# A change to a kernel

A Trainium2 kernel in raw Bass. Each change is traced through the code before it is run; then its result is given, and at the end why.

## The inputs

From the reference program:

~~~python
D_MODEL = 1024
BATCH = 1
SEQ = 256
DEPTH = 1
D_CONV = D_MODEL
CONV_WIDTH = 31
N_HEADS = 8
HEAD_DIM = 64
V_DIM = 2 * HEAD_DIM
ROT_DIM = HEAD_DIM // 4
ROPE_THETA = 500000.0
Q_BLOCK = 128
QK_W = N_HEADS * 2 * HEAD_DIM
V_W = N_HEADS * V_DIM
N_EXPERTS = 32
TOP_K = 4
D_FF = D_MODEL
SWIGLU_ALPHA = 1.702
SWIGLU_LIMIT = 7.0
EPS = 1e-6
IN_COLS = 2 * D_CONV + 2 * QK_W + V_W + 2 * D_MODEL
kernel_name = 'hybrid_conformer_diffattn_moe_block'
_drawn_inputs = setup_inputs
def setup_inputs(seed: int = 0) -> dict:
    key = jax.random.key(seed)
    ks = jax.random.split(key, 32)
    f32 = jnp.float32
    L = DEPTH
    def nrm(k, shape, scale):
        return jax.random.normal(k, shape, f32) * scale
    return {
        'x': nrm(ks[0], (BATCH, SEQ, D_MODEL), 1.0),
        'c': nrm(ks[1], (BATCH, D_MODEL), 1.0),
        'positions': (jnp.arange(SEQ, dtype=jnp.int32)[None, :]
                      + jax.random.randint(ks[2], (BATCH, 1), 0, 1024, dtype=jnp.int32)),
        'w_ada': nrm(ks[3], (L, D_MODEL, 6 * D_MODEL), 0.5 * D_MODEL ** -0.5),
        'b_ada': nrm(ks[4], (L, 6 * D_MODEL), 0.02),
        'norm1_g': 1.0 + nrm(ks[5], (L, D_MODEL), 0.1),
        'w_in': nrm(ks[6], (L, D_MODEL, IN_COLS), D_MODEL ** -0.5),
        'conv_w': nrm(ks[7], (L, CONV_WIDTH, D_CONV), CONV_WIDTH ** -0.5),
        'conv_b': nrm(ks[8], (L, D_CONV), 0.02),
        'conv_ln_g': 1.0 + nrm(ks[9], (L, D_CONV), 0.1),
        'conv_ln_b': nrm(ks[10], (L, D_CONV), 0.02),
        'w_conv_out': nrm(ks[11], (L, D_CONV, D_MODEL), D_CONV ** -0.5),
        'b_conv_out': nrm(ks[12], (L, D_MODEL), 0.02),
        'q_norm_g': 1.0 + nrm(ks[13], (L, HEAD_DIM), 0.1),
        'k_norm_g': 1.0 + nrm(ks[14], (L, HEAD_DIM), 0.1),
        'lambda_q1': nrm(ks[15], (L, HEAD_DIM), 0.1),
        'lambda_k1': nrm(ks[16], (L, HEAD_DIM), 0.1),
        'lambda_q2': nrm(ks[17], (L, HEAD_DIM), 0.1),
        'lambda_k2': nrm(ks[18], (L, HEAD_DIM), 0.1),
        'subln_g': 1.0 + nrm(ks[19], (L, V_DIM), 0.1),
        'w_attn_out': nrm(ks[20], (L, V_W, D_MODEL), V_W ** -0.5),
        'b_gate': nrm(ks[21], (L, 2 * D_MODEL), 0.02),
        'w_o': nrm(ks[22], (L, D_MODEL, D_MODEL), D_MODEL ** -0.5),
        'norm2_g': 1.0 + nrm(ks[23], (L, D_MODEL), 0.1),
        'w_router': nrm(ks[24], (L, D_MODEL, N_EXPERTS), D_MODEL ** -0.5),
        'b_router': nrm(ks[25], (L, N_EXPERTS), 0.01),
        'w_up': nrm(ks[26], (L, N_EXPERTS, D_MODEL, 2 * D_FF), D_MODEL ** -0.5),
        'b_up': nrm(ks[27], (L, N_EXPERTS, 2 * D_FF), 0.02),
        'w_down': nrm(ks[28], (L, N_EXPERTS, D_FF, D_MODEL), D_FF ** -0.5),
        'b_down': nrm(ks[29], (L, N_EXPERTS, D_MODEL), 0.02),
    }
def setup_inputs(seed=0):
    import zlib
    import numpy as np
    out = dict(_drawn_inputs(seed))
    spreads = {}
    factors = {'conv_b': 6.231,
     'conv_ln_g': 3.539,
     'conv_ln_b': 8.0,
     'b_conv_out': 6.887,
     'q_norm_g': 4.637,
     'k_norm_g': 5.349,
     'lambda_q1': 6.327,
     'lambda_k1': 8.0,
     'lambda_q2': 6.476,
     'lambda_k2': 8.0,
     'subln_g': 2.964,
     'b_gate': 8.0,
     'b_router': 4.571,
     'b_up': 8.0,
     'b_down': 8.0}
    for name, (base, spread) in spreads.items():
        noise = np.random.default_rng([zlib.crc32(name.encode()), seed]).standard_normal(out[name].shape)
        drawn = base * np.exp(spread * noise) if base else spread * noise
        out[name] = __import__('jax').numpy.asarray(drawn.astype(out[name].dtype))
    for name, factor in factors.items():
        out[name] = (out[name] * factor).astype(out[name].dtype)
    return out
~~~

## The kernel

This version passes the check below. Parts that the changes do not touch are left out, as marked.

~~~python
import math
from contextlib import ExitStack
import concourse.bass as bass
from concourse import mybir
F32 = mybir.dt.float32
BF16 = mybir.dt.bfloat16
I32 = mybir.dt.int32
U32 = mybir.dt.uint32
ALU = mybir.AluOpType
ACT = mybir.ActivationFunctionType
AX = mybir.AxisListType.X
P = 128
T = 256
TT = T // P
D = 1024
KD = D // P
NB = 512
HEADS = 8
HD = 64
VD = 128
ROT = 16
HALF = ROT // 2
THETA = 500000.0
TAPS = 31
PAD = TAPS - 1
EXPERTS = 32
TOPK = 4
SLOTS = 32
UCOLS = 64
GROUPS = P // SLOTS
CHUNKS = 6
EPS = 1e-6
PARTS = 5
MEAN_AT, VAR_AT = 2, 4
ALPHA = 1.702
LIMIT = 7.0
LAM_INIT = 0.2
SUBLN = 1.0 - LAM_INIT
BLOCKF = KD * NB
RING = 6
NSLOT = 11
GATE_SLOT, VALUE_SLOT, HEAD_SLOT, CONV_SLOT, SMALL_SLOT = 6, 7, 8, 9, 10
SLOT_ORDER = (0, VALUE_SLOT, 1, HEAD_SLOT, 2, 3, CONV_SLOT, GATE_SLOT, 4, 5, SMALL_SLOT)
MASKED = -1e30
ROUTED = 4096.0
TWO_PI = 6.283185307179586
TWO_PI_HI = 6.28125
TWO_PI_MID = 0.0019350051879882812
TWO_PI_LO = 3.0199159819567e-07
ROUND = 12582912.0
PI_F = 3.1415925
def build(nc, x, c, positions, w_ada, b_ada, norm1_g, w_in, conv_w, conv_b, conv_ln_g, conv_ln_b,
# ... lines 53 to 55 left out
    with ctx:
        def sb(name, shape, dt=F32):
            return ctx.enter_context(nc.sbuf_tensor(name, shape, dt))
        def sem(name):
            return ctx.enter_context(nc.semaphore(name))
        W = sb("weights", [P, NSLOT * BLOCKF])
        def slot(i, a=0, b=BLOCKF):
            return W[:, BLOCKF * i + a:BLOCKF * i + b]
# ... lines 64 to 68 left out
        unit_ends = sb("unit_ends", [1, EXPERTS], I32)
# ... lines 70 to 76 left out
        def small(shape, dt=F32):
            nonlocal carved
            size = math.prod(shape[1:])
            width = (size + 1) // 2 if dt == BF16 else size
            flat = W[0:shape[0], BLOCKF * SMALL_SLOT + carved:BLOCKF * SMALL_SLOT + carved + width]
            carved += width
            assert carved <= BLOCKF
            flat = flat if dt == F32 else flat.bitcast(dt)
            if len(shape) == 2:
                return flat
            names = "abc"[:len(shape) - 1]
            return flat.rearrange(f"p ({' '.join(names)}) -> p {' '.join(names)}", **dict(zip(names, shape[1:])))
# ... lines 89 to 148 left out
        identb = small([P, P], BF16)
        maskb = small([P, 3 * P], BF16)
# ... lines 151 to 191 left out
        routed = small([P, TT, EXPERTS], BF16)
        iota_e = small([P, UCOLS])
        iota_s = small([P, GROUPS, SLOTS])
        tri = small([EXPERTS, 2, 3, EXPERTS], BF16)
        m_col = small([EXPERTS, 2], BF16)
        ecol = small([3 * EXPERTS, 10])
        PS = [ctx.enter_context(nc.psum_tensor(f"bank{i}", [P, NB], F32)) for i in range(8)]
        UP, GX, DOWN, TR = PS[0], PS[1], PS[2], PS[3]
        Y = [[PS[4], PS[5]], [PS[6], PS[7]]]
        blk_full = [sem(f"blk_full{i}") for i in range(RING)]
        w_full = [sem(f"w_full{i}") for i in range(NSLOT)]
        chunk_used = [sem(f"chunk{j}_used") for j in range(CHUNKS)]
        in_c, in_x, in_rows, in_cols, in_small, in_bias, in_moe, in_rowsb, in_eb, in_rows2 = (
            sem(n) for n in ("in_c", "in_x", "in_rows", "in_cols", "in_small", "in_bias", "in_moe", "in_rowsb",
                             "in_eb", "in_rows2"))
        made = sem("constants_made")
        zeroed = sem("bias_rows_zeroed")
        c_ready, ada_done, xT_done = (sem(n) for n in ("c_ready", "ada_done", "xT_done"))
# ... lines 210 to 224 left out
        gate_ready, mixed, h_sq, h_rms, ws_ready, b2_done, pos0_ready = (
            sem(n) for n in ("gate_ready", "mixed", "h_sq", "h_rms", "ws_ready", "b2_done", "pos0_ready"))
        lg_ready, tw_ready, routed_ready, comb_ready, m_ready, oh_ready, units_ready = (
            sem(n) for n in ("lg_ready", "tw_ready", "routed_ready", "comb_ready", "m_ready",
                             "oh_ready", "units_ready"))
        mod_ready, ebias_ready, bias_step, conv_sum = (
            sem(n) for n in ("mod_ready", "ebias_ready", "bias_step", "conv_sum"))
# ... lines 232 to 235 left out
        UP_DONE, DOWN_DONE = chunk_used[3], chunk_used[5]
        out_left, out_right, stored, u_step = sem("out_left"), sem("out_right"), sem("stored"), sem("u_step")
        def block_of(w, col):
            return w[0, :, col:col + NB].rearrange("(k p) n -> p k n", p=P)
        def ada_block(col, i):
            return w_ada[0, :, col:col + 4 * NB].rearrange("(p k) n -> p k n", k=KD)[:, 2 * i:2 * i + 2, :]
        FIRST_ADA, FIRST_CONV = (0, 2, 3, 5), (1, 4)
# ... lines 243 to 262 left out
        SHIFT = (RING - len(blocks)) % RING
        def place(n):
            return (n + SHIFT) % RING
        def blk(n, k=KD):
            return W[:, place(n) * BLOCKF:(place(n) + 1) * BLOCKF].rearrange("p (k n) -> p k n", k=k)
        def first_ada(i, m):
            n, col = FIRST_ADA[i], D * m + T * i
            return (n, blk(n)[:, :, T * m:T * m + T], w_ada[0, :, col:col + T].rearrange("(p k) n -> p k n", k=KD))
        def first_conv(i):
            return blk(FIRST_CONV[i // 2], 8)[:, 4 * (i % 2):4 * (i % 2) + 4, :].rearrange("p (k h) n -> p k h n", h=2)
        def parts_of(n):
            return 0 if n in FIRST_CONV else 2 if n < CONV0 + 4 else 1
        loads_before = [sum(parts_of(m) for m in range(n + 1) if place(m) == place(n)) for n in range(len(blocks))]
        used = {}
        def used_by(n, use):
            used[n] = (bank_full[use % 4], use // 4 + 1)
        def chunk_slot(e, j):
            return (CHUNKS * e + j) % NSLOT
        def chunk_landed(e, j):
            return 16 * ((CHUNKS * e + j) // NSLOT + 1)
        def wslot(e, j):
            return slot(SLOT_ORDER[chunk_slot(e, j)])
        def up_chunk(e, g):
            return wslot(e, g).rearrange("p (r n) -> p r n", r=2)
        def down_chunk(e, h):
            return wslot(e, 4 + h).rearrange("p (g r n) -> p g r n", g=2, r=2)
        order = [("conv", i) for i in range(4, 8)]
        order += [("ada", 0)] + [("qk", i) for i in range(8)]
# ... lines 291 to 305 left out
        CONV_USE = use_of["conv", 4] - 4
        QK_USE = use_of["qk", 0]
        V_USE = [use_of["v", i] for i in range(4)]
        QKT_USE = use_of["qkT", 0]
        ADA_USE = [use_of["ada", 0], use_of["ada", 1]]
        YC_USE = [use_of["y_conv", i] for i in range(4)]
        OT_USE = use_of["oT", 0]
        YA_USE = use_of["y_attn", 0]
        MT_USE = use_of["mixT", 0]
        WO_USE = use_of["w_o", 0]
        M2T_USE = [use_of["mod2T", i] for i in range(2)]
        X1T_USE = [use_of["x1T", i] for i in range(4)]
        LGT_USE, LG_USE, RK_USE, GA_USE, END_USE, CT_USE, UN_USE = (
            use_of[n, 0] for n in ("lgT", "logits", "rank", "gather", "ends", "combT", "units"))
        assert GA_USE % 4 == 1
        MEAN_USE, VAR_USE = use_of["mean", 0], use_of["var", 0]
        def gate_use(h):
            return use_of["gate", h]
        def aT_use(h):
            return use_of["aT", h]
        def o_use(h):
            return use_of["o", h]
        for i in range(4):
            used[FIRST_ADA[i]] = (row_done, i + 1)
        for i in range(2):
            used[FIRST_CONV[i]] = ((quarter_done, 2), (lo_full, 4))[i]
        for i in range(3):
            for gi in range(2):
                used[ADA0[gi] + i] = (ada_done, 3 * gi + i + 1)
        for i in (2, 3):
            used_by(CONV0 + i, CONV_USE + 2 * i + 1)
        for i in range(4):
            used_by(QK0 + i, QK_USE + 2 * i + 1)
            used_by(GATE0 + i, gate_use(2 * i + 1))
        for i in range(2):
            used_by(ADA0[i] + 3, ADA_USE[i])
            used_by(V0 + i, V_USE[2 * i + 1])
            used_by(COUT0 + i, YC_USE[2 * i + 1])
            used_by(AOUT0 + i, YA_USE + 2 * i + 1)
            used_by(WO0 + i, WO_USE + 2 + i)
        def bank(use):
            return PS[use % 4]
        def conv_bank(k):
            return PS[4 + k] if k < 4 else bank(CONV_USE + k)
        def full(eng, use):
            eng.wait_ge(bank_full[use % 4], use // 4 + 1)
        def freed(eng, use):
            eng.wait_ge(bank_free[use % 4], use // 4 + 1)
        def fill(pe, use):
            if use >= 4:
                pe.wait_ge(bank_free[use % 4], use // 4)
        block = ctx.enter_context(nc.Block())
        @block.sync
        def _(sp):
            sp.dma_start(cT[:], c.rearrange("b (p k) -> p (b k)", k=KD)).then_inc(in_c, 16)
            sp.dma_start(x_tok[:], x[0].rearrange("(t p) d -> p t d", p=P)).then_inc(in_x, 16)
            for i in range(4):
                for m in range(2):
                    n, dst, src = first_ada(i, m)
                    sp.dma_start(dst, src).then_inc(blk_full[place(n)], 16)
                for h in range(2):
                    src = w_in[0, T * i:T * i + T, D * h:D * h + NB].rearrange("(k p) n -> p k n", p=P)
                    sp.dma_start(first_conv(i)[:, :, h, :], src).then_inc(conv_in[i], 16)
                if i == 0:
                    sp.wait_ge(zeroed, 1)
                    for m in range(2):
                        rows = b_ada[0, D * m:D * m + D].rearrange("(i j c) -> j i c", i=4, j=2)
                        dst = ada_bias[64 * m:64 * m + 64:32, 0, :].rearrange("j (i c) -> j i c", i=4)
                        sp.dma_start(dst, rows).then_inc(in_rows, 16)
            for n, src in enumerate(blocks):
                if n < RING:
                    continue
                sp.wait_ge(*used[n - RING])
                dst = blk(n, src.shape[1])
                for half in range(parts_of(n)):
                    pair = parts_of(n) == 2
                    sp.dma_start(dst[:, :, T * half:T * half + T] if pair else dst,
                                 src[:, :, half, :] if pair else src).then_inc(blk_full[place(n)], 16)
            def load_chunk(e, j):
                if j < 4:
                    src = w_up[0, e, 2 * P * j:2 * P * j + 2 * P, :].rearrange("(p r) n -> p (r n)", r=2)
                    dst = wslot(e, j)
                else:
                    src = w_down[0, e, NB * (j - 4):NB * (j - 4) + NB, :].rearrange("(g p r) n -> p g (r n)", g=2, r=2)
                    dst = wslot(e, j).rearrange("p (g n) -> p g n", g=2)
                sp.dma_start(dst, src).then_inc(w_full[chunk_slot(e, j)], 16)
            sp.wait_ge(*used[COUT0])
            load_chunk(0, 0)
            full(sp, OT_USE + 3)
            load_chunk(0, 1)
            sp.wait_ge(*used[COUT0 + 1])
            load_chunk(0, 2)
            sp.wait_ge(ebias_ready, 3 * PARTS)
            load_chunk(0, 3)
            for i in range(2):
                sp.wait_ge(*used[AOUT0 + i])
                load_chunk(0, 4 + i)
            full(sp, YA_USE + 3)
            load_chunk(1, 0)
            full(sp, MT_USE + 3)
            load_chunk(1, 1)
            for i in range(2):
                sp.wait_ge(*used[WO0 + i])
                load_chunk(1, 2 + i)
            sp.wait_ge(units_ready, 2)
            load_chunk(1, 4)
            for e in range(EXPERTS - 1):
                end = sp.value_load(unit_ends[0:1, e:e + 1], min_val=e + 1, max_val=UCOLS - 1)
                for j in range(CHUNKS):
                    n = CHUNKS * e + j + NSLOT
                    if n < CHUNKS * EXPERTS:
                        sp.wait_ge(chunk_used[j], end)
                        load_chunk(n // CHUNKS, n % CHUNKS)
            for tt in range(TT):
                for i, part_ready in enumerate((out_left, out_right)):
                    cs = slice(NB * i, NB * i + NB)
                    sp.wait_ge(part_ready, tt + 1)
                    sp.dma_start(out[0, tt * P:(tt + 1) * P, cs], x_tok[:, tt, cs]).then_inc(stored, 16)
            sp.wait_ge(stored, 16 * 2 * TT)
        @block.gpsimd
        def _(pool):
            g = nc.gpsimd
            n = 0
            def step(ins):
                nonlocal n
                n += 1
                ins.then_inc(made, 1)
                pool.wait_ge(made, n)
            step(g.memset(ones[:], 1.0))
            step(g.affine_select(out=ident[:], in_=ones[:], pattern=[[-1, P]], base=0, channel_multiplier=1,
                                 compare_op=ALU.is_equal, fill=0.0))
            step(g.tensor_copy(identb[:], ident[:]))
            step(g.memset(maskb[:], 0.0))
            for o in (0, 2 * P):
                step(g.affine_select(out=maskb[:, o:o + P], in_=maskb[:, o:o + P], pattern=[[-1, P]], base=0,
                                     channel_multiplier=1, compare_op=ALU.is_ge, fill=MASKED))
            step(g.memset(upper[:], 1.0))
            for tt in range(TT):
                step(g.affine_select(out=upper[:, tt, :], in_=upper[:, tt, :], pattern=[[1, T]], base=-P * tt,
                                     channel_multiplier=-1, compare_op=ALU.is_ge, fill=0.0))
                step(g.affine_select(out=upper[:, tt, :], in_=upper[:, tt, :], pattern=[[1, T]], base=-P * tt,
                                     channel_multiplier=-1, compare_op=ALU.not_equal, fill=ROUTED))
            step(g.memset(ones_b[:], 1.0))
            step(g.memset(down_b[:], -float(SLOTS)))
            step(g.tensor_tensor(esum[:], ident[:, 0:EXPERTS], ident[:, EXPERTS:2 * EXPERTS], ALU.add))
            for i in (2, 3):
                step(g.tensor_tensor(esum[:], esum[:], ident[:, EXPERTS * i:EXPERTS * i + EXPERTS], ALU.add))
            step(g.iota(thr[:], pattern=[[SLOTS, T // SLOTS]], base=0, channel_multiplier=0,
                        allow_small_or_imprecise_dtypes=True))
            step(g.memset(thr[:, 0:1], -1.0))
            step(g.memset(tri[:], 1.0))
# ... lines 457 to 460 left out
            for q in range(3):
                step(g.affine_select(out=bsel[32 * q:32 * q + 32, :, :], in_=bsel[32 * q:32 * q + 32, :, :],
                                     pattern=[[-1, 6], [0, P]], base=0, channel_multiplier=1,
                                     compare_op=ALU.is_equal, fill=0.0))
            step(g.iota(iota_e[:], pattern=[[1, UCOLS]], base=0, channel_multiplier=0,
                        allow_small_or_imprecise_dtypes=True))
            step(g.iota(iota_s[:], pattern=[[0, GROUPS], [1, SLOTS]], base=0, channel_multiplier=0,
                        allow_small_or_imprecise_dtypes=True))
            for j in range(HALF):
                step(g.memset(inv_f[:, j:j + 1], float(THETA ** (-2.0 * j / ROT))))
            step(g.memset(u_conv[:, :, 0:PAD], 0.0))
            pool.wait_ge(in_rowsb, 16 * 6)
            m = 0
            def part(ins, sem_, n):
                ins.then_inc(sem_, 1)
                pool.wait_ge(sem_, n)
            def parts(dst, src, rest, sem_, n):
                part(g.tensor_copy(dst[0:96, :], src[0:96, :]), sem_, n + 1)
                part(g.tensor_tensor(rest[0:96, :], src[0:96, :], dst[0:96, :], ALU.subtract), sem_, n + 2)
                for q in (1, 2):
                    rows = slice(32 * q, 32 * q + 32)
                    part(g.tensor_copy(dst[rows, :], rest[rows, :]), sem_, n + 2 + q)
                part(g.tensor_tensor(dst[64:96, :], rest[64:96, :], dst[64:96, :], ALU.subtract), sem_, n + PARTS)
            parts(bias_b, bias_f, bias_f, bias_step, 0)
            for gi in range(2):
                pool.wait_ge(bank_free[ADA_USE[gi] % 4], ADA_USE[gi] // 4 + 1)
            pool.wait_ge(sc_full, HEADS)
            for piece in range(3):
                src = b_up[0, :, D * piece:D * piece + D] if piece < 2 else b_down[0]
                dst = ebias[:, D * piece:D * piece + D]
                for q in range(3):
                    pool.dma_start(ebias_f[32 * q:32 * q + 32, :], src).then_inc(in_eb, 16)
                if piece == 0:
                    pool.wait_ge(swish_ready, KD)
                    for i in range(2):
                        for q in range(4):
                            pool.dma_start(gate1[32 * q:32 * q + 32, NB * i:NB * i + NB],
                                           modrow2[32 * i:32 * i + 32, 0, :]).then_inc(mod_ready, 16)
                        for q in range(2):
                            pool.dma_start(gate2[64 * i + 32 * q:64 * i + 32 * q + 32, :],
                                           modrow2[64 + 32 * i:96 + 32 * i, 1, :]).then_inc(mod_ready, 16)
                    pool.wait_ge(mod_ready, 16 * 12)
                pool.wait_ge(in_eb, 48 * (piece + 1))
                parts(dst, ebias_f, ebias_r, ebias_ready, PARTS * piece)
            pool.wait_ge(bank_full[LGT_USE % 4], LGT_USE // 4 + 1)
            g.memset(Cmb, 0.0).then_inc(cmb_ready, 1)
            g.memset(oe, 0.0).then_inc(oe_ready, 1)
        MADE = 1 + 1 + 1 + 1 + 2 + 1 + 2 * TT + 2 + 3 + 2 + (1 + 2) + (1 + 3) + 1 + 1 + HALF + 1
        @block.scalar
        def _(act_e):
            s = nc.scalar
            def load(dst, src, into):
                act_e.dma_start(dst, src).then_inc(into, 16)
            act_e.wait_ge(in_c, 16)
            s.activation(c_sig[:], cT[:], ACT.Sigmoid).then_inc(act_step, 1)
            act_e.wait_ge(zeroed, 1)
            taps_by_tile = conv_w[0].rearrange("w (k p) -> (w k) p", p=P)
            for a, b in ((0, P), (P, 2 * P - 16), (2 * P - 16, TAPS * KD)):
                load(convw_rows[a % P:a % P + b - a, a // P, :], taps_by_tile[a:b, :], in_cols)
            for i, w in enumerate((conv_b, conv_ln_g, conv_ln_b)):
                load(col_rows[8 * i:8 * i + 8, :], w[0].rearrange("(k p) -> k p", p=P), in_cols)
            load(col_rows[24:25, :], subln_g, in_cols)
            load(col_rows[32:40, :], norm1_g[0].rearrange("(k p) -> k p", p=P), in_cols)
            load(norm2_rows, norm2_g[0].rearrange("(k c) -> k c", c=T), in_cols)
            act_e.wait_ge(in_x, 16)
            for tt in range(TT):
                s.activation(buf_k[:, tt, :], x_tok[:, tt, :], ACT.Square, accum_out=ssq[:, tt:tt + 1]).then_inc(x_ssq, 1)
            act_e.wait_ge(x_ssq, TT)
            act_e.wait_ge(zeroed, 1)
            s.activation(rstd[:, 0:TT], ssq[:, 0:TT], ACT.Sqrt, scale=1.0 / D, bias=eps[:]).then_inc(x_ssq, 1)
            for i in range(4):
                act_e.wait_ge(xT_done, 1 + 2 * (i // 2))
                act_e.wait_ge(mod1_ready, i + 1)
                s.activation(h1T[:, 2 * i, :], PS[2][:, T * (i % 2):T * (i % 2) + T], ACT.Identity,
                             scale=mod1[:, 1, 2 * i:2 * i + 1], bias=mod1[:, 0, 2 * i:2 * i + 1]).then_inc(h1T_low, 1)
            for i, w in enumerate((lambda_q1, lambda_k1, lambda_q2, lambda_k2)):
                load(lam_in[:, i, :], w.to_broadcast([P, HD]), in_small)
            for i, w in enumerate((q_norm_g, k_norm_g)):
                load(qk_g[:, i, :], w.to_broadcast([P, HD]), in_small)
            for tt in range(TT):
                load(pos_i[:, tt:tt + 1], positions[0, tt * P:(tt + 1) * P].rearrange("(p o) -> p o", o=1), in_small)
            def glu_gate(k):
                if k < 4:
                    act_e.wait_ge(lo_full, k + 1)
                else:
                    full(act_e, CONV_USE + k)
                    act_e.wait_ge(lo_free, k - 3)
                s.activation(sg_conv[:, k % 4, :], conv_bank(k)[:, T:2 * T], ACT.Sigmoid).then_inc(glu_sig, 1)
            for k in range(5):
                glu_gate(k)
            for q in range(3):
                load(bias_f[32 * q:32 * q + 4, :], b_gate[0].rearrange("(i n) -> i n", n=NB), in_rowsb)
                load(bias_f[32 * q + 4:32 * q + 6, :], b_conv_out[0].rearrange("(i n) -> i n", n=NB), in_rowsb)
            load(br_b[:], b_router.to_broadcast([P, EXPERTS]), in_bias)
            load(wr.rearrange("p (k r) e -> p k (r e)", r=2),
                 w_router[0].rearrange("(k c r) e -> c k (r e)", k=4, r=2), in_moe)
            for gi in range(4):
                load(ada_bias[32 * gi:32 * gi + 32, 1:3, :],
                     b_ada[0:1, :].rearrange("o (g i n) -> o g i n", g=3, i=4)[:, 1:3, gi, :].to_broadcast([32, 2, NB]), in_rows2)
            glu_gate(5)
            act_e.wait_ge(rope_arg, 1)
# ... lines 562 to 579 left out
            for i in range(8):
                full(act_e, QKT_USE + i)
                dst = (qT if i < 4 else kT)[:, 2 * (i % 4):2 * (i % 4) + 2, :]
                s.copy(dst, bank(QKT_USE + i)[:, :].rearrange("p (h t) -> p h t", h=2)).then_inc(
                    bank_free[(QKT_USE + i) % 4], 1)
            def keep_aT(h):
                use = aT_use(h)
                full(act_e, use)
                s.copy(aT[:], bank(use)[:, 0:384]).then_inc(bank_free[use % 4], 1)
            def attended(h):
                use = o_use(h)
                full(act_e, use)
                for tt in range(TT):
                    s.activation(qk_junk[:, P * tt:P * tt + P], bank(use)[:, P * tt:P * tt + P], ACT.Square,
                                 accum_out=ssq[:, tt * 8 + h:tt * 8 + h + 1]).then_inc(o_ready, 1)
            for h in range(HEADS):
                par = h % 2
                act_e.wait_ge(s_max, h + 1)
                for part in range(2):
                    sc = PS[4 + 2 * par + part]
                    for blk_q, (a, b) in enumerate(((0, P), (P, 3 * P))):
                        at = 2 * blk_q + part
# ... lines 602 to 637 left out
            def square(tt, half):
                freed(act_e, WO_USE + 2 * tt + half)
                if tt or half:
                    act_e.wait_ge(h_sq, 2 * tt + half)
                s.activation(junk, x_tok[:, tt, NB * half:NB * half + NB], ACT.Square,
                             accum_out=h_ss[:, half, tt:tt + 1]).then_inc(h_sq, 1)
            def keep_x1T(i):
                tt, half = i // 2, i % 2
                full(act_e, X1T_USE[i])
                s.copy(x1T[:, 4 * half:4 * half + 4, P * tt:P * tt + P],
                       bank(X1T_USE[i])[:, :].rearrange("p (k t) -> p k t", k=4)).then_inc(bank_free[X1T_USE[i] % 4], 1)
# ... lines 649 to 668 left out
            s.copy(combT, bank(CT_USE)[0:EXPERTS, 0:T]).then_inc(bank_free[CT_USE % 4], 1)
            act_e.wait_ge(units_ready, 2)
            count = act_e.value_load(unit_ends[0:1, EXPERTS - 1:EXPERTS], min_val=EXPERTS, max_val=UCOLS - 1)
            with act_e.Fori(0, count) as u:
                act_e.wait_ge(glu_ready, u + 1)
# ... lines 674 to 683 left out
        def _(dve):
            v = nc.vector
            n = 0
            def step(ins):
                nonlocal n
                n += 1
                ins.then_inc(dve_step, 1)
                dve.wait_ge(dve_step, n)
# ... lines 692 to 696 left out
            v.tensor_tensor(c_act[:], c_sig[:].unsqueeze(2).to_broadcast([P, KD, 32]),
                            cT[:].unsqueeze(2).to_broadcast([P, KD, 32]), ALU.mult).then_inc(c_ready, 1)
            dve.wait_ge(x_ssq, TT + 1)
            step(v.reciprocal(rstd[:, 0:TT], rstd[:, 0:TT]))
# ... lines 701 to 722 left out
            def ada_row(gi):
                use = ADA_USE[gi]
                dve.wait_ge(in_rows2, 64)
                full(dve, use)
                v.tensor_tensor(modrow2[:, gi, :], bank(use)[:, :], ada_bias[:, 1 + gi, :], ALU.add).then_inc(bank_free[use % 4], 1)
            def glu_tile(k):
                dve.wait_ge(glu_sig, k + 1)
                v.tensor_tensor(u_conv[:, k, PAD:PAD + T], conv_bank(k)[:, 0:T], sg_conv[:, k % 4, :],
                                ALU.mult).then_inc(lo_free if k < 4 else bank_free[(CONV_USE + k) % 4], 1)
            def tap(k, w):
                at = KD * w + k
                return convw[:, at:at + 1]
            def conv(pair, w0, w1):
# ... lines 736 to 743 left out
                for w in range(w0, w1):
                    for k in tiles:
# ... lines 746 to 748 left out
                        else:
                            dve.wait_ge(dve_step, n if w == w0 or (w == TAPS - 1 and k == tiles[1]) else n - 1)
                            ins = v.scalar_tensor_tensor(acc, u_conv[:, k, w:w + T], tap(k, w), acc,
                                                         ALU.mult, ALU.add)
# ... lines 753 to 761 left out
            dve.wait_ge(in_small, 16 * 8)
            dve.wait_ge(made, MADE)
            step(v.tensor_copy(pos_f[:], pos_i[:]))
            ang = rope[:, 0, :, :]
# ... lines 766 to 801 left out
            for i in range(8):
# ... lines 803 to 810 left out
                v.tensor_tensor(dst, bank(use)[:, :].rearrange("p (g e) -> p g e", g=8),
                                qk_ss[:, 1, :].unsqueeze(2).to_broadcast([P, 8, HD]), ALU.mult).then_inc(bank_free[use % 4], 1)
                dve.wait_ge(bank_free[use % 4], use // 4 + 1)
                step(v.tensor_tensor(dst, dst, qk_g[:, which, :].unsqueeze(1).to_broadcast([P, 8, HD]), ALU.mult))
# ... lines 815 to 827 left out
            def columns(gi, first):
                return bank(M2T_USE[gi])[:, :].rearrange("p (h r q z) -> p q h r z", h=2, r=2, q=4)[:, first:first + 2, :, :, 0]
# ... lines 830 to 838 left out
            def keep_o(h):
                use = o_use(h)
                if h == 0:
                    full(dve, QKT_USE + 7)
                dve.wait_ge(o_ready, 2 * h + 2)
                v.tensor_copy(o_tok[:, :, VD * h:VD * h + VD],
                              bank(use)[:, 0:2 * VD].rearrange("p (t e) -> p t e", t=2)).then_inc(bank_free[use % 4], 1)
            def swish(k):
                dve.wait_ge(sw_sig, k + 1)
                step(v.tensor_scalar(conv_acc[:, k, :], conv_acc[:, k, :], cols[:, 8 + k:9 + k], cols[:, 16 + k:17 + k],
                                     ALU.mult, ALU.add))
                v.tensor_tensor(conv_acc[:, k, :], conv_acc[:, k, :], u_conv[:, k, 0:T], ALU.mult).then_inc(swish_ready, 1)
# ... lines 851 to 896 left out
            v.tensor_tensor(o_tok[:].rearrange("p t (h e) -> p (t h) e", h=HEADS),
                            o_tok[:].rearrange("p t (h e) -> p (t h) e", h=HEADS),
                            rstd[:].unsqueeze(2).to_broadcast([P, 16, VD]), ALU.mult).then_inc(on_ready, 1)
            dve.wait_ge(in_moe, 16)
            dve.wait_ge(in_bias, 16)
# ... lines 902 to 905 left out
            v.tensor_tensor(wr_sum[0:1, :], wr_sum[0:1, :], br_b[0:1, :], ALU.add).then_inc(ws_ready, 1)
            v.tensor_tensor(wr[:], wr[:], mod2[:, 1, :].unsqueeze(2).to_broadcast([P, KD, EXPERTS]), ALU.mult).then_inc(ws_ready, 1)
            dve.wait_ge(gate_ready, TT)
            for i in range(4):
# ... lines 910 to 921 left out
            def add_branch(tt, half):
                use = WO_USE + 2 * tt + half
                cs = slice(NB * half, NB * half + NB)
                full(dve, use)
                step(v.tensor_tensor(bank(use)[:, :], bank(use)[:, :], gate1[:, cs], ALU.mult))
                v.tensor_tensor(x_tok[:, tt, cs], x_tok[:, tt, cs], bank(use)[:, :], ALU.add).then_inc(bank_free[use % 4], 1)
# ... lines 928 to 955 left out
            places = (P, TT * TOPK, EXPERTS)
            step(v.tensor_tensor(comb4, iota_e[:, 0:EXPERTS].unsqueeze(1).to_broadcast(places),
                                 topn[:].unsqueeze(2).to_broadcast(places), ALU.is_equal))
            v.tensor_reduce(routed[:], comb4.rearrange("p (t k) e -> p t e k", t=TT), axis=AX,
                            op=ALU.max).then_inc(routed_ready, 1)
# ... lines 961 to 979 left out
            full(dve, END_USE)
            step(v.tensor_copy(unit_ends[:], bank(END_USE)[0:1, 32:32 + EXPERTS]))
            v.tensor_copy(ecol[:, 3:5], bank(END_USE)[0:3 * EXPERTS, 0:2]).then_inc(bank_free[END_USE % 4], 1)
            freed(dve, END_USE)
# ... lines 984 to 986 left out
            v.scalar_tensor_tensor(ubase, iota_e[e, :], ecol[e, 4:5], onehot[e, :], ALU.subtract, ALU.mult).then_inc(oh_ready, 1)
            v.tensor_copy(sel, onehot[:, 0:1].to_broadcast([3 * EXPERTS, SLOTS])).then_inc(sel_ready, 1)
            def apply_mod(link, at, done):
                seen = GX[:, T:2 * T].rearrange("p (r g s) -> p r g s", r=2, g=GROUPS)
                to = xgT.rearrange("p r (g s) -> p r g s", g=GROUPS)
                link(v.tensor_tensor(to, seen, xg_scale.unsqueeze(3).to_broadcast([P, 2, GROUPS, SLOTS]), ALU.mult), at)
                v.tensor_tensor(to, to, xg_shift.unsqueeze(3).to_broadcast([P, 2, GROUPS, SLOTS]), ALU.add).then_inc(done, 1)
            dve.wait_ge(xt_done, 1)
            apply_mod(lambda ins, at: step(ins), 0, xm_ready)
            full(dve, UN_USE)
            b = bank(UN_USE)
            v.tensor_copy(upos, b[:, 0:TT * UCOLS].rearrange("p (t u) -> p t u", t=TT)).then_inc(units_ready, 1)
            v.tensor_copy(uwt, b[:, 128:128 + TT * UCOLS].rearrange("p (t u) -> p t u", t=TT)).then_inc(units_ready, 1)
            dve.wait_ge(units_ready, 2)
            def make_pick(u):
                for tt in range(TT):
                    ins = v.tensor_scalar(pick[:, tt, :], place_s[:, 0, :], upos[:, tt, bass.ds(u, 1)], rstd2[:, tt:tt + 1],
                                          ALU.is_equal, ALU.mult)
                ins.then_inc(pick_ready, 1)
            def make_sel(u):
                v.tensor_copy(sel, onehot[:, bass.ds(u, 1)].to_broadcast([3 * EXPERTS, SLOTS])).then_inc(sel_ready, 1)
            count = dve.value_load(unit_ends[0:1, EXPERTS - 1:EXPERTS], min_val=EXPERTS, max_val=UCOLS - 1)
            PER_UNIT = 3
            with dve.Fori(0, count) as u:
                def link(ins, k):
                    ins.then_inc(u_step, 1)
                    dve.wait_ge(u_step, u * PER_UNIT + k)
# ... lines 1014 to 1038 left out
        def _(pe):
            t = nc.tensor
            def wait_block(n):
                pe.wait_ge(blk_full[place(n)], 16 * loads_before[n])
            def ada_rows(use, n0, i):
                wait_block(n0 + i)
                for k in (2 * i, 2 * i + 1):
                    for gi in range(4):
                        ins = t.matmul(bank(use)[32 * gi:32 * gi + 32, :], c_act[:, k, :], blk(n0 + i, 2)[:, k % 2, NB * gi:NB * gi + NB],
                                       start=(k == 0), stop=(k == KD - 1))
                ins.then_inc(*((ada_done, 1) if i < 3 else (bank_full[use % 4], 1)))
            def mod_row(i):
                if i:
                    pe.wait_ge(mod1_ready, i)
                wait_block(FIRST_ADA[i])
                for k in range(KD):
                    for gi in range(4):
                        ins = t.matmul(PS[0][32 * gi:32 * gi + 32, 0:P], c_act[:, k, :], blk(FIRST_ADA[i])[:, k, P * gi:P * gi + P],
                                       start=(k == 0), stop=(k == KD - 1))
                ins.then_inc(row_done, 1)
            def mod_col(i):
                pe.wait_ge(row_kept, i + 1)
                t.transpose(PS[0][:, P:2 * P], modrow[:, P * i:P * i + P], ident[:]).then_inc(col_done, 1)
            def turn_x(i):
                for odd in range(2):
                    for j in range(2):
                        k = 4 * i + 2 * j + odd
                        for tt in range(TT):
                            ins = t.transpose(PS[2 + odd][:, T * j + P * tt:T * j + P * tt + P], h1[:, tt, P * k:P * k + P], ident[:])
                    ins.then_inc(xT_done, 1)
            def conv_rows(i, tiles):
                for k in tiles:
                    for half in range(2):
                        for kk in range(2):
                            ins = t.matmul(PS[4 + k][:, T * half:T * half + T], first_conv(i)[:, kk, half, P * k:P * k + P],
                                           h1T[:, 2 * i + kk, :], start=False, stop=True,
                                           skip_group_check=True)
                    if i == 3:
                        ins.then_inc(lo_full, 1)
                    elif k == 3:
                        ins.then_inc(quarter_done, 1)
            pe.wait_ge(c_ready, 1)
            mod_row(0)
            pe.wait_ge(made, MADE)
            for k in range(4):
                t.matmul(PS[4 + k].rearrange("p (a c) -> p a c", a=4), identb[:],
                         maskb[:, P:2 * P].unsqueeze(1).to_broadcast([P, 4, P]), start=True, stop=True, skip_group_check=True)
            pe.wait_ge(xn_ready, TT)
            turn_x(0)
            pe.wait_ge(in_cols, 16 * 9)
            rest = TAPS * KD - P
            t.transpose(PS[1][:, 0:P], convw_rows[:, 0, :], ident[:])
            t.transpose(PS[1][:, P:P + rest], convw_rows[0:rest, 1, :], ident[0:rest, 0:rest])
            t.transpose(PS[1][:, T:T + 40], col_rows[:, :], ident[0:40, 0:40])
            for r in range(2):
                ins = t.transpose(PS[1][:, T + 40 + 4 * r:T + 44 + 4 * r], norm2_rows.rearrange("p (c r) -> p r c", r=2)[:, r, :],
                                  ident[0:4, 0:4])
            ins.then_inc(vec_done, 1)
            mod_col(0)
            for i in range(4):
                pe.wait_ge(h1T_low, i + 1)
                pe.wait_ge(h1T_high, i + 1)
                pe.wait_ge(conv_in[i], 32)
                conv_rows(i, (0, 1))
                if i == 1:
                    turn_x(1)
                if i < 3:
                    mod_row(i + 1)
                conv_rows(i, (2,))
                if i < 3:
                    mod_col(i + 1)
                conv_rows(i, (3,))
            for k in range(4, KD):
                use, n0 = CONV_USE + k, CONV0 + k // 2
                fill(pe, use)
                if k % 2 == 0:
                    wait_block(n0)
                for half in range(2):
# ... lines 1117 to 1121 left out
            def proj(use, lhsT, tt, n, bias=None):
                fill(pe, use)
                if bias is not None:
                    t.matmul(bank(use)[:, :], bsel[:, bias, :], bias_b[:], start=True, stop=False)
                for k in range(KD):
                    ins = t.matmul(bank(use)[:, :], lhsT[:, k, P * tt:P * tt + P], blk(n)[:, k, :],
                                   start=(k == 0 and bias is None), stop=(k == KD - 1))
                ins.then_inc(bank_full[use % 4], 1)
            fill(pe, ADA_USE[0])
# ... lines 1131 to 1139 left out
            def value(i):
                if i % 2 == 0:
                    wait_block(V0 + i // 2)
                proj(V_USE[i], h1T, i % 2, V0 + i // 2)
# ... lines 1144 to 1155 left out
            for i in range(8):
                use = QKT_USE + i
                fill(pe, use)
                src = (q_tok, k_tok)[i // 4]
                col = 2 * (i % 4)
                pe.wait_ge(qk_ready, 16 if i >= 4 else 8)
                for hh in range(2):
                    for tt in range(TT):
                        ins = t.transpose(bank(use)[:, T * hh + P * tt:T * hh + P * tt + P],
                                          src[:, tt, P * (col + hh):P * (col + hh) + P], ident[:])
                ins.then_inc(bank_full[use % 4], 1)
            for i in range(8):
                if i >= 4:
                    pe.wait_ge(bank_free[(QKT_USE + i) % 4], (QKT_USE + i) // 4 + 1)
            def turn(h):
                use = aT_use(h)
                fill(pe, use)
                pe.wait_ge(pa_ready, h + 1)
                for k in range(3):
                    ins = t.transpose(bank(use)[:, P * k:P * k + P], pa[:, P * k:P * k + P], ident[:])
                ins.then_inc(bank_full[use % 4], 1)
            def attend(h):
                use = aT_use(h)
                fill(pe, o_use(h))
                pe.wait_ge(bank_free[use % 4], use // 4 + 1)
                vh = v_tok[:, :, VD * h:VD * h + VD]
                use = o_use(h)
                o = bank(use)
                t.matmul(o[:, 0:VD], aT[:, 0:P], vh[:, 0, :], start=True, stop=True)
                t.matmul(o[:, VD:2 * VD], aT[:, P:2 * P], vh[:, 0, :], start=True, stop=False)
                t.matmul(o[:, VD:2 * VD], aT[:, 2 * P:3 * P], vh[:, 1, :], start=False, stop=True).then_inc(
                    bank_full[use % 4], 1)
            pe.wait_ge(bias_step, PARTS)
            pe.wait_ge(lo_free, 4)
            for h in range(HEADS):
# ... lines 1191 to 1193 left out
                for part in range(2):
                    t.matmul(PS[4 + 2 * par + part][:, 0:384], identb[:], maskb[:], start=True, stop=False)
                for blk_q, (a, b) in enumerate(((0, P), (P, 3 * P))):
                    for part in range(2):
                        rows = slice(HD * part, HD * part + HD)
                        ins = t.matmul(PS[4 + 2 * par + part][:, a:b], qT[rows, h, P * blk_q:P * blk_q + P], kT[rows, h, 0:b - a],
                                       start=False, stop=(blk_q == 1))
                ins.then_inc(sc_full, 1)
# ... lines 1202 to 1204 left out
                fill(pe, gate_use(h))
                t.matmul(bank(gate_use(h))[:, :], bsel[:, h // 2, :], bias_b[:], start=True, stop=False)
                for k in range(KD):
                    if h and k == KD // 2:
                        turn(h - 1)
                    ins = t.matmul(bank(gate_use(h))[:, :], h1T[:, k, P * par:P * par + P], blk(n)[:, k, :],
# ... lines 1211 to 1214 left out
                if h == MEAN_AT:
                    fill(pe, MEAN_USE)
                    pe.wait_ge(conv_sum, 1)
                    t.matmul(bank(MEAN_USE)[:, 0:T], ones[:], ln_std[:], start=True, stop=True).then_inc(
                        bank_full[MEAN_USE % 4], 1)
                if h == VAR_AT:
                    fill(pe, VAR_USE)
                    pe.wait_ge(conv_sum, 2)
                    t.matmul(bank(VAR_USE)[:, 0:T], ones[:], ln_std[:], start=True, stop=True).then_inc(
                        bank_full[VAR_USE % 4], 1)
            turn(HEADS - 1)
            attend(HEADS - 1)
            def conv_out(i):
                if i % 2 == 0:
                    wait_block(COUT0 + i // 2)
                proj(YC_USE[i], conv_acc, i % 2, COUT0 + i // 2, 4 + i // 2)
# ... lines 1231 to 1269 left out
            def turn_x1(i):
                use, tt, half = X1T_USE[i], i // 2, i % 2
                fill(pe, use)
                for j in range(4):
                    kk, r = 2 * half + j // 2, j % 2
                    ins = t.transpose(bank(use)[:, P * j:P * j + P],
                                      x_tok[:, tt, T * kk:T * kk + T].rearrange("p (c r) -> p r c", r=2)[:, r, :], ident[:])
                ins.then_inc(bank_full[use % 4], 1)
            def seed(tt, i):
                t.matmul(Y[tt][i][:, :], ident[:], x_tok[:, tt, NB * i:NB * i + NB], start=True, stop=True, skip_group_check=True)
# ... lines 1280 to 1291 left out
            fill(pe, RK_USE)
            t.matmul(bank(RK_USE)[:, T + EXPERTS:T + 2 * EXPERTS], ones[:], wr_sum[:], start=True, stop=True).then_inc(b2_done, 1)
            fill(pe, LG_USE)
            freed(pe, LGT_USE)
# ... lines 1296 to 1312 left out
            def gather():
                for tt in range(TT):
                    for g in range(GROUPS):
                        ins = t.matmul(GX[SLOTS * g:SLOTS * g + SLOTS, 0:T], pick[:, tt, :], x_tok[:, tt, T * g:T * g + T],
                                       start=(tt == 0), stop=(tt == TT - 1))
                ins.then_inc(gathered, 1)
            def transpose_halves(bank_, at, src):
                for r in range(2):
                    ins = t.transpose(bank_[:, at + P * r:at + P * r + P], src.rearrange("p (c r) -> p r c", r=2)[:, r, :], ident[:])
                return ins
            def combine(done=None):
                for tt in range(TT):
                    for i in range(2):
                        rows = slice(P // 2 * i, P // 2 * i + P // 2)
                        ins = t.matmul(Y[tt][i][:, :], Cmb[rows, P * tt:P * tt + P], oe[rows, :], start=False, stop=True,
                                       skip_group_check=True)
                        if done is not None:
                            ins.then_inc(done, 1)
            def bias_rows(bank_, groups, col):
                for n_, g in enumerate(groups):
                    t.matmul(bank_[SLOTS * g:SLOTS * g + SLOTS, :], sel, ebias[:, col + NB * n_:col + NB * n_ + NB],
                             start=True, stop=False)
# ... lines 1335 to 1343 left out
            t.matmul(bank(END_USE)[0:1, 32:32 + EXPERTS], m_col[:, 0:1], tri[:, 0, 0, :],
                     start=True, stop=True).then_inc(bank_full[END_USE % 4], 1)
            pe.wait_ge(xs_ready, 1)
            transpose_halves(GX, T, xg).then_inc(xt_done, 1)
# ... lines 1348 to 1365 left out
            pe.wait_ge(ebias_ready, 3 * PARTS)
            pe.wait_ge(units_ready, 2)
            def unit(e, u):
                pe.wait_ge(xm_ready, u + 1)
                pe.wait_ge(sel_ready, u + 1)
                bias_rows(UP, range(GROUPS), 0)
                for j in range(4):
                    w = up_chunk(e, j)
                    pe.wait_ge(w_full[chunk_slot(e, j)], chunk_landed(e, j))
                    for r in range(2):
                        for g in range(GROUPS):
                            ins = t.matmul(UP[SLOTS * g:SLOTS * g + SLOTS, :], xgT[:, r, SLOTS * j:SLOTS * j + SLOTS],
                                           w[:, r, NB * g:NB * g + NB], start=False, stop=(j == 3 and r == 1))
                    ins.then_inc(chunk_used[j], 1)
                pe.wait_ge(oe_ready, u + 1)
                pe.wait_ge(cmb_ready, u + 1)
# ... lines 1382 to 1393 left out
                for h in range(2):
                    w = down_chunk(e, h)
                    pe.wait_ge(w_full[chunk_slot(e, 4 + h)], chunk_landed(e, 4 + h))
                    for g in range(2):
                        at = SLOTS * (2 * h + g)
                        for i in range(2):
                            for r in range(2):
                                rows = slice(SLOTS * (2 * i + r), SLOTS * (2 * i + r) + SLOTS)
                                ins = t.matmul(DOWN[rows, :], actT[:, r, at:at + SLOTS], w[:, g, r, NB * i:NB * i + NB],
                                               start=(r == 1 and h == 0 and g == 0), stop=(h == 1 and g == 1))
                    ins.then_inc(chunk_used[4 + h], 1)
            begin = 0
            for e in range(EXPERTS):
# ... lines 1407 to 1414 left out
_INS = ['x', 'c', 'positions', 'w_ada', 'b_ada', 'norm1_g', 'w_in', 'conv_w', 'conv_b', 'conv_ln_g', 'conv_ln_b',
        'w_conv_out', 'b_conv_out', 'q_norm_g', 'k_norm_g', 'lambda_q1', 'lambda_k1', 'lambda_q2', 'lambda_k2',
        'subln_g', 'w_attn_out', 'b_gate', 'w_o', 'norm2_g', 'w_router', 'b_router', 'w_up', 'b_up', 'w_down', 'b_down']
def kernel(**inputs):
# ... lines 1419 to 1423 left out
    for name in _INS:
        a = _np.ascontiguousarray(inputs[name])
        arrays[f"in_{name}"] = a
        args.append(nc.dram_tensor(f"in_{name}", a.shape, mybir.dt.from_np(a.dtype), kind="ExternalInput").ap())
    args.append(nc.dram_tensor("out_0", (1, T, D), F32, kind="ExternalOutput").ap())
# ... lines 1429 to 1432 left out
~~~

## The check

Each version is built for the chip and then run in the instruction-level simulator with its race detector on. The run must end, and the outputs must be finite and agree with the reference within bounds. A version can fail by a data race, a semaphore race, a deadlock, NaN or inf, wrong values, a read of memory that it has not written, or a refusal by the build. The simulator fills memory that was never written with NaN and refuses most reads of bytes that still belong to an earlier tile.

## Change 1, to the kernel above

~~~diff
--- before.py
+++ after.py
@@ -354,6 +354,14 @@
         def fill(pe, use):
             if use >= 4:
                 pe.wait_ge(bank_free[use % 4], use // 4)
+        def load_chunk(queue, e, j):
+            if j < 4:
+                src = w_up[0, e, 2 * P * j:2 * P * j + 2 * P, :].rearrange("(p r) n -> p (r n)", r=2)
+                dst = wslot(e, j)
+            else:
+                src = w_down[0, e, NB * (j - 4):NB * (j - 4) + NB, :].rearrange("(g p r) n -> p g (r n)", g=2, r=2)
+                dst = wslot(e, j).rearrange("p (g n) -> p g n", g=2)
+            queue.dma_start(dst, src).then_inc(w_full[chunk_slot(e, j)], 16)
         block = ctx.enter_context(nc.Block())
         @block.sync
         def _(sp):
@@ -381,41 +389,31 @@
                     pair = parts_of(n) == 2
                     sp.dma_start(dst[:, :, T * half:T * half + T] if pair else dst,
                                  src[:, :, half, :] if pair else src).then_inc(blk_full[place(n)], 16)
-            def load_chunk(e, j):
-                if j < 4:
-                    src = w_up[0, e, 2 * P * j:2 * P * j + 2 * P, :].rearrange("(p r) n -> p (r n)", r=2)
-                    dst = wslot(e, j)
-                else:
-                    src = w_down[0, e, NB * (j - 4):NB * (j - 4) + NB, :].rearrange("(g p r) n -> p g (r n)", g=2, r=2)
-                    dst = wslot(e, j).rearrange("p (g n) -> p g n", g=2)
-                sp.dma_start(dst, src).then_inc(w_full[chunk_slot(e, j)], 16)
             sp.wait_ge(*used[COUT0])
-            load_chunk(0, 0)
+            load_chunk(sp, 0, 0)
             full(sp, OT_USE + 3)
-            load_chunk(0, 1)
+            load_chunk(sp, 0, 1)
             sp.wait_ge(*used[COUT0 + 1])
-            load_chunk(0, 2)
+            load_chunk(sp, 0, 2)
             sp.wait_ge(ebias_ready, 3 * PARTS)
-            load_chunk(0, 3)
+            load_chunk(sp, 0, 3)
             for i in range(2):
                 sp.wait_ge(*used[AOUT0 + i])
-                load_chunk(0, 4 + i)
+                load_chunk(sp, 0, 4 + i)
             full(sp, YA_USE + 3)
-            load_chunk(1, 0)
+            load_chunk(sp, 1, 0)
             full(sp, MT_USE + 3)
-            load_chunk(1, 1)
+            load_chunk(sp, 1, 1)
             for i in range(2):
                 sp.wait_ge(*used[WO0 + i])
-                load_chunk(1, 2 + i)
-            sp.wait_ge(units_ready, 2)
-            load_chunk(1, 4)
+                load_chunk(sp, 1, 2 + i)
             for e in range(EXPERTS - 1):
                 end = sp.value_load(unit_ends[0:1, e:e + 1], min_val=e + 1, max_val=UCOLS - 1)
                 for j in range(CHUNKS):
                     n = CHUNKS * e + j + NSLOT
-                    if n < CHUNKS * EXPERTS:
+                    if n < CHUNKS * EXPERTS and n % CHUNKS < 4:
                         sp.wait_ge(chunk_used[j], end)
-                        load_chunk(n // CHUNKS, n % CHUNKS)
+                        load_chunk(sp, n // CHUNKS, n % CHUNKS)
             for tt in range(TT):
                 for i, part_ready in enumerate((out_left, out_right)):
                     cs = slice(NB * i, NB * i + NB)
@@ -505,6 +503,15 @@
             pool.wait_ge(bank_full[LGT_USE % 4], LGT_USE // 4 + 1)
             g.memset(Cmb, 0.0).then_inc(cmb_ready, 1)
             g.memset(oe, 0.0).then_inc(oe_ready, 1)
+            pool.wait_ge(units_ready, 2)
+            load_chunk(g, 1, 4)
+            for e in range(EXPERTS - 1):
+                end = pool.value_load(unit_ends[0:1, e:e + 1], min_val=e + 1, max_val=UCOLS - 1)
+                for j in range(CHUNKS):
+                    n = CHUNKS * e + j + NSLOT
+                    if n < CHUNKS * EXPERTS and n % CHUNKS >= 4:
+                        pool.wait_ge(chunk_used[j], end)
+                        load_chunk(g, n // CHUNKS, n % CHUNKS)
         MADE = 1 + 1 + 1 + 1 + 2 + 1 + 2 * TT + 2 + 3 + 2 + (1 + 2) + (1 + 3) + 1 + 1 + HALF + 1
         @block.scalar
         def _(act_e):
~~~

### Trace

1. The hunks, in order.
   - Hunk 1 defines `load_chunk(queue, e, j)` at build scope. It has the same source and destination patterns and the same `w_full[chunk_slot(e, j)]` increment of 16, issued on `queue`.
   - Hunk 2, on the sync queue: the local `load_chunk` goes and nine calls gain `sp`. `sp.wait_ge(units_ready, 2)` and `load_chunk(1, 4)` are removed. The expert loop keeps only chunks with `n % CHUNKS < 4`.
   - Hunk 3, on Pool after the memsets of `Cmb` and `oe`: `pool.wait_ge(units_ready, 2)`, `load_chunk(g, 1, 4)`, then an expert loop with a `value_load` of `unit_ends` for chunks with `n % CHUNKS >= 4`.

2. Which queue loads what? In the loop, n = 6e + j + 11, so n % 6 = (j + 5) % 6. j = 0 gives 5 and j = 5 gives 4, both on Pool. j = 1, 2, 3, 4 give 0, 1, 2, 3, all on sync. At e = 0, Pool loads n = 11 (1,5) and n = 16 (2,4), while sync loads n = 12 to 15 (2,0) to (2,3). At e = 15, n runs 101 to 106: Pool has 101 (16,5) and 106 (17,4). At e = 30, n runs 191 to 196 and the limit is 192, so only n = 191 (31,5) remains, with j = 0, on Pool. Together with (1,4), n = 10, every chunk is loaded exactly once.

3. Can two queues adding to one `w_full` semaphore mix their counts? Slot 0 takes n = 0 on sync, 11 on Pool, 22 (3,4) on Pool, 33 (5,3) on sync. The page "DMA: Bandwidth & Descriptors" of the Trainium skill warns that two DMAs in flight on one semaphore can meet each other's wait. Here load 11 starts after `pool.wait_ge(chunk_used[0], end)`. PE's increment of `chunk_used[0]` comes from a matmul issued after `pe.wait_ge(w_full[chunk_slot(e, j)], chunk_landed(e, j))`, which is 16 for n = 0. The full 16 have therefore arrived before the next 16 begin. The same chain holds for 22 and 33, so at most one load per semaphore is in flight.

4. Does any slot get overwritten while it is read? Load n replaces chunk n - 11 = (e, j), and its queue waits for `chunk_used[j]` to reach `end`, the last unit of expert e. For n = 10 the slot is `SLOT_ORDER[10]`, the small slot that holds `upper`-like constants, `routed`, `iota_e` and `tri`. The guard `units_ready` at 2 moved to Pool with that load, so the old protection is kept. Pool's own last printed writes are the two memsets, whose carving lies in left-out lines; the load's guard on DVE and PE is the unchanged one. Whether `Cmb` or `oe` sits in that slot is not shown. PE needs both through `oe_ready` and `cmb_ready` inside the unit, so a place there would already have conflicted with the old load.

5. Can Pool and sync block each other? Pool waits on `chunk_used[0]` for (0,0), which sync loaded early. PE then reaches chunks 4 and 5 of expert 0, both loaded before the loop, and releases `chunk_used[5]`. PE's expert 1 needs n = 11, which depends on (0,0) only. Each load depends only on a chunk eleven places earlier, and each queue takes its loads in rising n. No cycle follows.

6. Operands: a DMA from `nc.gpsimd` between DRAM and SBUF with F32 on both sides needs no cast and no transpose, so SWDGE can take it. Existing code already issues DMAs on Pool. `slot`, `wslot` and `chunk_slot` are defined before the moved function's calls. Descriptors: up chunks are not moved, and a down chunk has contiguous runs of `(r n)`, 2 × 1024 floats, two per partition. That is small.

7. Now each printed reader of `unit_ends`. Its printed writer is DVE: `full(dve, END_USE)` then `step(v.tensor_copy(unit_ends[:], bank(END_USE)[0:1, 32:32 + EXPERTS]))`. `step` waits for the copy itself, and only later come the two `then_inc(units_ready, 1)`. A wait for `units_ready` at 2 therefore orders a reader after the write. Pool has that wait before its `value_load`. The scalar engine has `act_e.wait_ge(units_ready, 2)` before its own. DVE is the writer.

8. Sync: which wait stands before `end = sp.value_load(unit_ends[0:1, e:e + 1], ...)` at e = 0? The deleted lines held `sp.wait_ge(units_ready, 2)`. That wait looked like part of the (1,4) load, but it also covered this read. What precedes the read now is `sp.wait_ge(*used[WO0 + 1])` and `load_chunk(sp, 1, 3)`. `used[WO0 + 1]` is (`bank_full` of use WO_USE + 3), the completion of the last `w_o` projection. Nothing there waits for END_USE or for any DVE step after it.

9. Is the writer perhaps ordered before that by another path? The write depends on the bank of END_USE, which PE fills by `t.matmul(bank(END_USE)[0:1, 32:32 + EXPERTS], m_col[:, 0:1], tri[:, 0, 0, :], ...)`. Ahead of it come the routing results of DVE, the logits, the x1T transposes and `add_branch`. `add_branch(1, 1)` itself starts with `full(dve, use)` on WO_USE + 3, the very event that releases sync. So the write is a long chain downstream of the event sync waits for. Sync only issues one DMA in between, and issuing does not block. The read comes far earlier than the write.

10. What does the read return? `unit_ends` is its own SBUF tensor, `[1, EXPERTS]` I32, and no printed line writes it earlier; lines 692 to 696 and others are left out and are not guessed at. The read meets bytes that were never written, filled with the simulator's NaN pattern. As an integer that pattern lies outside min_val = 1 to max_val = 63. Were the read accepted anyway, the later DVE write would be a write unordered with sync's read; a huge value in `end` would hold sync at `sp.wait_ge(chunk_used[1], end)` for ever. A small value would let a load overwrite a slot still in use.

11. Other places: the final stores on sync wait for `out_left` and `out_right`, unchanged. The later `value_load` calls at e = 1 and up follow only `chunk_used` waits that depend on the bad `end`, so they do not mend the first one.

12. Weighing: the split over two queues, the shared `w_full` counts and the slot reuse all hold. The fault is the lost `units_ready` wait on sync. It shows three faces: a never-written read, an unordered read and write of `unit_ends`, and a hang. The first is met in time at the `value_load`, well before DVE's write could expose the race. The forecast is a failure by reading unwritten memory, with a reported data race as the nearest alternative.

Verdict before the run: it reads memory that it has not written, or goes out of bounds (chance of passing: 3 in 100).

### Result

The version read memory that it had not written, or went out of bounds.

~~~text
RuntimeError: Attempt to read data for sbuf tensor unit_ends (id: 12) accessed memory that's uninitialized
~~~

## Trying a fix

Step 8 found this fault: the message names `unit_ends`, the tensor of sync's first `sp.value_load`, which lost `sp.wait_ge(units_ready, 2)` in hunk 2. A repair must put that wait back ahead of sync's expert loop, while load (1,4) stays on Pool behind Pool's own wait.

~~~diff
--- before.py
+++ after.py
@@ -408,4 +408,5 @@
                 sp.wait_ge(*used[WO0 + i])
                 load_chunk(sp, 1, 2 + i)
+            sp.wait_ge(units_ready, 2)
             for e in range(EXPERTS - 1):
                 end = sp.value_load(unit_ends[0:1, e:e + 1], min_val=e + 1, max_val=UCOLS - 1)
~~~

The restored wait puts DVE's copy into `unit_ends` before every read on sync, and `units_ready` rises without help from sync, so no cycle arises. Pool's read has its own wait. What remains is the split itself, not yet run: down chunks through Pool's software descriptors, `load_chunk` called with `g` rather than `pool`, and `w_full` semaphores fed from two queues, whose counts are ordered through `chunk_used`. These look sound, though the first fault may hide a refusal. Chance of passing: 82 in 100.

The patched version stopped with an error in the simulator.

~~~text
RuntimeError: Attempt to update semaphore #106 w_full0 in software dma but it must start at 0 and instead its value is 16
~~~

### A second try, on top of the first

The first fault is gone: the `unit_ends` message no longer appears, and one it hid now shows. The message says that a software DMA met `w_full0` at 16 where it must start at 0. `load_chunk(sp, 0, 0)` uses `w_full[0]` and brings it to 16. Pool's load of n = 11, chunk (1,5), has slot 11 % 11 = 0 and adds to the same semaphore through `load_chunk(g, ...)`. Steps 3 and 6 checked counts and operands, not this rule; the page "DMA: Bandwidth & Descriptors" of the Trainium skill asks for a dedicated semaphore that is 0 at its first DMA use. Hunk 3 set it off, and other slots repeat the mix. Pool's loads need semaphores of their own, and `chunk_landed` must count per queue. Four serve, by chunk kind and expert parity.

~~~diff
--- before.py
+++ after.py
@@ -201,4 +201,5 @@
         blk_full = [sem(f"blk_full{i}") for i in range(RING)]
         w_full = [sem(f"w_full{i}") for i in range(NSLOT)]
+        w_full_pool = [sem(f"w_full_pool{i}") for i in range(4)]
         chunk_used = [sem(f"chunk{j}_used") for j in range(CHUNKS)]
         in_c, in_x, in_rows, in_cols, in_small, in_bias, in_moe, in_rowsb, in_eb, in_rows2 = (
@@ -280,5 +281,14 @@
             return (CHUNKS * e + j) % NSLOT
         def chunk_landed(e, j):
-            return 16 * ((CHUNKS * e + j) // NSLOT + 1)
+            n = CHUNKS * e + j
+            if chunk_by_pool(n):
+                return 16 * ((e + 1) // 2)
+            return 16 * sum(not chunk_by_pool(m) for m in range(n % NSLOT, n + 1, NSLOT))
+        def chunk_by_pool(n):
+            return n >= CHUNKS and n % CHUNKS >= 4
+        def chunk_full(e, j):
+            if chunk_by_pool(CHUNKS * e + j):
+                return w_full_pool[2 * (j - 4) + e % 2]
+            return w_full[chunk_slot(e, j)]
         def wslot(e, j):
             return slot(SLOT_ORDER[chunk_slot(e, j)])
@@ -362,5 +372,5 @@
                 src = w_down[0, e, NB * (j - 4):NB * (j - 4) + NB, :].rearrange("(g p r) n -> p g (r n)", g=2, r=2)
                 dst = wslot(e, j).rearrange("p (g n) -> p g n", g=2)
-            queue.dma_start(dst, src).then_inc(w_full[chunk_slot(e, j)], 16)
+            queue.dma_start(dst, src).then_inc(chunk_full(e, j), 16)
         block = ctx.enter_context(nc.Block())
         @block.sync
@@ -1402,5 +1412,5 @@
                 for h in range(2):
                     w = down_chunk(e, h)
-                    pe.wait_ge(w_full[chunk_slot(e, 4 + h)], chunk_landed(e, 4 + h))
+                    pe.wait_ge(chunk_full(e, 4 + h), chunk_landed(e, 4 + h))
                     for g in range(2):
                         at = SLOTS * (2 * h + g)
~~~

Each semaphore now has one queue and starts at 0. On Pool's, loads lie 12 chunks apart: (e+2,4) waits for the use of (e,5), and (e+2,5) for that of (e+1,0), both after PE's wait for the earlier load. Sync's counts skip Pool's loads; n = 21 gives 16 on `w_full[10]`. Risks are the semaphore total, which rises by four, a left-out user of `w_full`, and a further rule for software DMAs. None looks likely. Chance of passing: 84 in 100.

The patched version passed the check.

The run confirms both repairs together, though not on a chip; none tested the semaphore patch alone. It cures the fault and keeps the two-queue split. It gives up one shared `w_full` semaphore per slot, spends four more, and keeps Pool's and sync's waits for `units_ready`. The first try's "`units_ready` rises without help from sync" is too wide: PE first needs blocks that sync loaded earlier; only later sync loads are not needed. Its "These look sound" fell to `w_full0`.

## Why change 1 failed

Two rules decide the case. The first comes from the code and the skill: engines run independently and are ordered only by semaphores. Before the change, sync's wait in front of the (1,4) load also stood before the first `value_load`, and `step` had waited for DVE's copy before either `units_ready` increment.

The second was hidden by the first: a semaphore must still be 0 when a software DMA first adds to it, as the message says of `w_full0`, which sync's load had already raised to 16. The Trainium skill's page "DMA: Bandwidth & Descriptors" asks for a dedicated semaphore that is 0 at its first DMA use. Ordering the two queues' loads keeps the counts apart, but does not meet that rule. Before the change, sync alone made every chunk load, so no software DMA touched `w_full`. The patched version gives Pool's loads semaphores that only Pool's DMAs raise, and `chunk_landed` counts each queue's loads by themselves.

A chip would be harmed too by the early read. The load would take stale bytes as `end`; a small value lets a weight DMA overwrite a slot still in use, and a large one can hold sync for ever. Not run.

The trace in hindsight. The forecast was right about the first failure. Step 8 decided it, by seeing that the deleted wait had guarded the `value_load` as well as the (1,4) load; step 7 supplied the writer and step 9 the distance between them. The result settles step 10: the simulator refused the read itself, before any hang or reported race.

The second run overturns part of the rest. Step 3's chain of waits does keep two loads on one semaphore from being in flight together, but step 12's verdict that the shared `w_full` counts hold does not stand, and step 6's approval of the Pool DMAs looked at operands and descriptors and left out the semaphore. The chunk split of step 2 holds on a recount, and the pass of the patched version now tests Pool's half of it. Step 9 leans on left-out lines for where `add_branch` is called and for the routing chain, and step 4 leaves the place of `Cmb` and `oe` open.

To carry over. When a DMA moves to another queue together with the wait in front of it, check what later reads on the old queue, such as a `value_load` of a computed count, that wait also ordered. Where the new queue is Pool's, check too that the completion semaphore is dedicated to Pool's DMAs and still 0 at the first of them, and give those loads their own where it is not.
